# A change to a kernel

A Trainium2 kernel in raw Bass. Each change is traced through the code before it is run; then its result is given, and at the end why.

## The inputs

From the reference program:

~~~python
D_MODEL = 1024
BATCH = 1
SEQ = 256
DEPTH = 2
CHUNK = 64
EPS = 1e-6
ROPE_BASE = 10000.0
RET_HEADS = 4
RET_DIM = 128
RET_VDIM = 128
ATT_HEADS = 8
ATT_DIM = 64
ATT_LEFT_CHUNKS = 8
REL_CLIP = 128
REL_SIZE = CHUNK - 1 + REL_CLIP + 1
SB_HEADS = 16
SB_DIM = 64
SB_BLOCK = 128
N_EXPERTS = 16
N_GROUPS = 4
TOP_K = 2
D_EXPERT = 512
N_EVEN = (DEPTH + 1) // 2
N_ODD = DEPTH // 2
RET_W = RET_HEADS * RET_DIM
RET_VW = RET_HEADS * RET_VDIM
ATT_W = ATT_HEADS * ATT_DIM
EVEN_IN = 2 * RET_W + 2 * RET_VW + 3 * ATT_W
EVEN_MIX = RET_VW + ATT_W
EVEN_SPLITS = (RET_W, 2 * RET_W, 2 * RET_W + RET_VW, 2 * RET_W + 2 * RET_VW,
               2 * RET_W + 2 * RET_VW + ATT_W, 2 * RET_W + 2 * RET_VW + 2 * ATT_W)
SB_W = SB_HEADS * SB_DIM
ODD_IN = 3 * SB_W
HEAD_DIM = 64
ROPE_DIM = HEAD_DIM // 4
ROPE_THETA = 500000.0
Q_BLOCK = 128
FOX_HEADS = D_MODEL // (2 * HEAD_DIM)
NSA_HEADS = D_MODEL // (2 * HEAD_DIM)
NSA_KV_GROUPS = 2
NSA_HPG = NSA_HEADS // NSA_KV_GROUPS
def setup_inputs(seed=0):
    out = dict(first_inputs(seed))
    for name, value in second_inputs(seed + 1).items():
        if name != "x":
            out[name + "_2"] = value
    return out
def setup_inputs(seed=0):
    import zlib
    import numpy as np
    out = dict(_drawn_inputs(seed))
    spreads = {}
    factors = {'att_q_norm_g': 8.0,
     'att_k_norm_g': 3.837,
     'ev_cmp_pos_k_2': 29.431,
     'ev_cmp_pos_v_2': 4.089,
     'od_lambda_2': 8.0,
     'od_subln_g_2': 64.0,
     'att_rel_bias': 3.241}
    for name, (base, spread) in spreads.items():
        noise = np.random.default_rng([zlib.crc32(name.encode()), seed]).standard_normal(out[name].shape)
        drawn = base * np.exp(spread * noise) if base else spread * noise
        out[name] = __import__('jax').numpy.asarray(drawn.astype(out[name].dtype))
    for name, factor in factors.items():
        out[name] = (out[name] * factor).astype(out[name].dtype)
    return out
~~~

## The kernel

This version passes the check below. Parts that the changes do not touch are left out, as marked.

~~~python
import concourse.bass as bass
from concourse import mybir
from contextlib import ExitStack
import numpy as np
F32 = mybir.dt.float32
F32R = mybir.dt.float32r
I32 = mybir.dt.int32
ALU = mybir.AluOpType
ACT = mybir.ActivationFunctionType
AX = mybir.AxisListType
S, D = 256, 1024
TB = S // 128
KD = D // 128
CHUNK = 64
RET_HEADS, RET_DIM = 4, 128
ATT_HEADS = 8
HD = 64
EXPERTS, GROUPS, PER_GROUP, D_EXP = 16, 4, 4, 512
D_FF = 2816
EVEN_IN, ODD_IN, EV_IN, OD_IN = 3584, 3072, 2848, 3072
# ... lines 21 to 26 left out
NEG = -1.0e30
EPS = 1e-6
FFN_STEP = 256
# ... lines 30 to 37 stand in the diff
    def __init__(self, sem, at=0):
        self.sem, self.at, self.n = sem, at, 0
    def up(self):
        self.n += 1
        return self.sem, 1
    def now(self):
        return self.sem, self.at + self.n
class Plan:
    def __init__(self):
        self.tiles, self.chunks, self.turns, self.splits = [], [], {}, []
# ... lines 48 to 76 left out
        self.chunks.append(dict(q=len(self.chunks), tile=tile, ready=ready, evac=evac, done=self.evac[evac]))
# ... lines 78 to 83 left out
    st = {"ada": []}
# ... lines 85 to 144 left out
def build(nc, a, out):
    plan, st = make_plan()
    tiles, chunks, turns = plan.tiles, plan.chunks, plan.turns
    ctx = ExitStack()
    with ctx:
        def sb(name, shape, dt=F32):
            return ctx.enter_context(nc.sbuf_tensor(name, shape, dt))
        def sem(name):
            return ctx.enter_context(nc.semaphore(name))
# ... lines 154 to 158 left out
        NB = sb("normed", [128, TB, D])
        PR = sb("projected", [128, TB * EVEN_IN])
        QK = sb("qk_features", [128, 16, S])
        AUX = sb("aux", [128, 3072])
# ... lines 163 to 165 left out
        CS = sb("constants", [128, a["consts"].shape[1]])
        GM = sb("feature_gains", [128, 12, KD])
        MOD = sb("modulation", [128, 2, 48])
        SCL = sb("gain_times_scale", [128, 4, KD])
        ABF = sb("ada_bias_features", [128, 2, 48])
        CF = sb("c_features", [128, KD])
        AG = sb("qk_norm_gains", [128, 3])
# ... lines 173 to 176 left out
        SCR = sb("scratch", [128, 8, 384])
        ST = sb("small", [128, 320])
        VAR = sb("variance", [128, 32])
        ROOT = sb("root", [128, 32])
        RSD = sb("reciprocal_root", [128, 32])
        SS = sb("square_sums", [128, 8])
        PART = sb("partial_variance", [128, 4])
        EPS_ = sb("epsilon", [128, 1])
        WARM = sb("unused_results", [128, 40])
        KEY = sb("slot_key", [128, TB])
        CMB = sb("combine", [128, TB, PER_GROUP])
        FINI = sb("finisher", [128, TB])
# ... lines 189 to 197 left out
        ident, ones = CS[:, 0:128], CS[:, 256:384]
        before = CS[:, 128:256]
        strict = CS[:, 128:512]
        upto = CS[:, 512:640]
        after = CS[:, 640:768]
# ... lines 203 to 212 left out
        bias = AUX[:, :].rearrange("p (h n) -> p h n", h=ATT_HEADS)
        HT = QK[:, 0:8, :]
# ... lines 215 to 224 stand in the diff
        SCRF = SCR[:, :, :].rearrange("p a n -> p (a n)")
        PS = ctx.enter_context(nc.psum_tensor("banks", [128, 8, 512], F32))
        B = [PS[:, i, :] for i in range(8)]
        ADA_ON_DVE = [j for j in range(24) if j not in ADA_ON_PE]
# ... lines 229 to 234 stand in the diff
        high_ready, split_ready = sem("weights_high_ready"), sem("weights_split")
        features_high, features_split = sem("features_high_ready"), sem("features_split")
        feature_turned, ffn_rows = sem("feature_transposed"), sem("ffn_rows_ready")
# ... lines 238 to 240 left out
        copied = {"act": sem("chunk_taken_by_act"), "dve": sem("chunk_taken_by_dve")}
# ... lines 242 to 249 left out
        consts_loaded, more_loaded, late_loaded = sem("consts_loaded"), sem("more_loaded"), sem("late_loaded")
# ... lines 251 to 257 left out
        probs_copied = [sem("probs_copied_by_act"), sem("probs_copied_by_dve")]
        values_ready, out_high, out_split = sem("weighted_values"), sem("attention_out_high"), sem("attention_out_split")
# ... lines 260 to 267 stand in the diff
        ret_values, ret_squared = sem("retention_values"), sem("retention_squared")
# ... lines 269 to 300 left out
        YE = PR[:, 0:4096]
        SEL = PR[:, 4096:4352].rearrange("p (t n) -> p t n", t=TB)
# ... lines 303 to 316 left out
            return ap[:, i * size // 2:(i + 1) * size // 2]
# ... lines 318 to 324 stand in the diff
        STICKS = 8
# ... lines 326 to 347 left out
        class Pairs:
            def __init__(self, name, P=None):
                self.name, self.wide = name, name[:2] == "ca"
                self.keys = [256, 256] if self.wide else [128, 256]
                self.width = sum(self.keys)
                self.first, self.first_out, count, self.out_banks = {
# ... lines 354 to 359 stand in the diff
                kind, p, b = name[:2], i, 0
                if name == "b0" and i >= 4:
                    kind, p, b = "nsa", (i - 4) // 2, (i - 4) % 2
                elif name == "b0":
                    kind = "fox"
                d = dict(kind=kind, p=p, b=b, out=p, k=p, opens=True, closes=True, heads=[])
# ... lines 366 to 369 left out
                for e in range(2):
# ... lines 371 to 385 left out
                    if kind == "a0":
                        masks = [bias[:, h, 0:128], bias[:, h, 128:384]]
                        v = [P[:, jb, 3072 + HD * h:3072 + HD * (h + 1)] for jb in range(TB)]
                    elif kind == "ca":
                        masks = [nomask, nomask]
                        v = [MV[:, int(name[2]), jb, HD * h:HD * (h + 1)] for jb in range(TB)]
                    else:
                        masks = causal
# ... lines 394 to 424 left out
        CONSTS, MORE, LATE = 16 * 3, 16 * 8, 16 * 3
        block = ctx.enter_context(nc.Block())
# ... lines 427 to 555 left out
        def _(eng):
# ... lines 557 to 577 left out
            def features_wait(count=1):
                feats[0] += count
                eng.wait_ge(features_split, feats[0])
# ... lines 581 to 601 left out
            def turn_feature(source, k, tbs=range(TB), first=0):
                for tb in tbs:
                    block, by = source(k, tb)
                    dst = B[first + k % 4][:, tb * 128:(tb + 1) * 128]
                    if by is ident:
                        mm = eng.transpose(dst, block, ident)
                    else:
                        mm = eng.matmul(dst, block, by, start=True, stop=True)
                if tbs[-1] == TB - 1:
                    mm.then_inc(feature_turned, 1)
            def of_normed(k, tb):
                return NB[:, tb, k * 128:(k + 1) * 128], ident
# ... lines 614 to 673 left out
            def modulate_a0(x):
                j, bank = ADA_A0_ORDER[x], 6 + x % 2
                if x >= 2:
                    eng.wait_ge(mod_taken, 4 + ADA_EVEN + x - 1)
                if j not in ADA_ON_PE:
                    modulate(j, bank)
                    return
                for i, t in enumerate(st["ada"][j]):
                    loaded(t)
                    w = slot(t).rearrange("p (k n) -> p k n", k=4)
                    for k in range(4):
                        at = 4 * i + k
                        mm = eng.matmul(B[bank][:, :], CF[:, at:at + 1].to_broadcast([128, 128]), w[:, k, :],
                                        start=at == 0, stop=at == KD - 1)
                    mm.then_inc(*used.up())
# ... lines 689 to 920 left out
            P0 = pview(EVEN_IN)
            def turn_a0(x, at):
                if x >= 2:
# ... lines 924 to 931 stand in the diff
                eng.matmul(b[:, 0:256], kT[:, 0:128], qT, start=True, stop=True)
                eng.matmul(b[:, 256:384], kT[:, 128:256], qT[:, 128:256], start=True, stop=True)\
                    .then_inc(ret_scores, 1)
            def retention_values(h):
# ... lines 936 to 939 left out
                b, s_, v = B[2 + h // 2], SCR[:, h, :], (lambda jb: P0[:, jb, 1024 + 128 * h:1152 + 128 * h])
                eng.matmul(b[:, at:at + 128], s_[:, 0:128], v(0), start=True, stop=True)
                eng.matmul(b[:, at + 128:at + 256], s_[:, 128:256], v(0), start=True, stop=False)
                eng.matmul(b[:, at + 128:at + 256], s_[:, 256:384], v(1), start=False, stop=True).then_inc(ret_values, 1)
# ... lines 944 to 950 stand in the diff
                if j == 5:
# ... lines 952 to 958 left out
            def in_last_group():
                eng.wait_ge(a0_taken, 8)
                for h in range(2, RET_HEADS):
                    retention_scores(h)
            project("even_in", fresh=by_pair, between=in_even, halfway=in_last_group)
            for h in range(RET_HEADS):
# ... lines 965 to 978 stand in the diff
            project("even_out")
# ... lines 980 to 983 left out
            project("odd_in", fresh=by_pair, between=lambda j: modulation((2, 3)) if 2 <= j else None)
            eng.wait_ge(mod_taken, 20)
            P1 = pview(ODD_IN)
            eng.wait_ge(copied["act"], chunks[st["odd_in"][-1][1][-1]]["done"])
# ... lines 988 to 1166 left out
        def _(eng):
# ... lines 1168 to 1177 left out
            def splits(end):
                while at_split[0] < end:
                    s = at_split[0]
                    at_split[0] += 1
                    t = tiles[plan.splits[s]]
                    for i in range(2):
                        eng.wait_ge(w_loaded[t["slot"]][i], t["loaded"])
                        if s >= SPLITS and i == 0:
                            eng.wait_ge(weights_used, tiles[plan.splits[s - SPLITS]]["order"] + 1)
                        eng.activation(half_of(high(s), i, t["size"]), half_of(slot(t["n"]), i, t["size"]), ACT.Copy)\
                           .then_inc(high_ready, 1)
# ... lines 1189 to 1210 left out
            features = [0]
            def take_features(count, gain=lambda k: 1.0, first=0):
                for k in range(count):
                    features[0] += 1
                    eng.wait_ge(feature_turned, features[0])
                    eng.activation(HH[:, k, :], B[first + k % 4][:, 0:S], ACT.Copy, scale=gain(k)).then_inc(features_high, 1)
# ... lines 1217 to 1237 left out
            def root(width, count):
                roots[0] += 1
                eng.wait_ge(var_ready, roots[0])
                take_root(VAR, width, count)
# ... lines 1242 to 1251 left out
            def root_of(sums, part, to):
# ... lines 1253 to 1255 left out
                eng.activation(ROOT[:, to:to + 1], SS[:, sums:sums + 1], ACT.Sqrt, scale=1.0 / D,
                               bias=PART[:, part:part + 1]).then_inc(root_ready, 1)
# ... lines 1258 to 1265 left out
            def norm_new_x(done):
                for tb in range(TB):
                    for h in range(2):
                        eng.wait_ge(x_ready, done - 3 + 2 * tb + h)
                        square(JUNK[2 * tb + h], X[:, tb, h * 512:(h + 1) * 512], 4 + 2 * h + tb)
                    root_of(6 + tb, 2 + tb, 2 + tb)
            def norm_whole_x(done):
                warm(ACT.Sqrt)
                for tb in range(TB):
                    eng.wait_ge(x_ready, done - 1 + tb)
# ... lines 1276 to 1281 left out
            def norm_project(name, done):
                qs = [(q, j, tb) for j, (_, pair_) in enumerate(st[name]) for tb, q in enumerate(pair_)]
                warm(ACT.Sqrt)
                for j, (ts, _) in enumerate(st[name]):
                    splits(tiles[ts[1]]["split"] + 3)
                norm_rows(chunk_places(qs))
                norm_new_x(done)
# ... lines 1289 to 1295 stand in the diff
                        for e in range(2):
                            for tb in range(TB):
                                i = 2 * e + tb
                                eng.wait_ge(shifted, 4 * (u0 + t) + i + 1)
                                p = pairs.probs(t, e)[:, pairs.score_cols(tb)]
                                eng.activation(p, p, ACT.Exp, scale=-1.0, bias=small(SHIFT, t)[:, i:i + 1],
                                               accum_out=small(SUMS, t)[:, i:i + 1]).then_inc(probs_ready, 1)
                    if 1 <= t <= n:
                        u = u0 + t - 1
                        eng.wait_ge(probs_turned, 2 * u + 1)
                        if t >= 3 or (pairs.wide and t >= 2):
                            eng.wait_ge(values_ready, u if pairs.wide else u - 1)
                        eng.activation(pairs.turned(t - 1, 0), B[4][:, 0:pairs.width], ACT.Copy)\
                           .then_inc(probs_copied[0], 1)
                    if t >= 2 and pairs.items[t - 2]["closes"]:
                        d = pairs.items[t - 2]
                        eng.wait_ge(values_ready, u0 + t - 1)
# ... lines 1313 to 1318 stand in the diff
                    if t < n:
# ... lines 1320 to 1326 left out
                    if 1 <= t <= n:
# ... lines 1328 to 1331 left out
                        eng.activation(diff_turned_at(h), B[4 + h % 2][:, 0:384], ACT.Copy).then_inc(diff_copied, 1)
                    if t >= 3:
# ... lines 1334 to 1336 left out
                        for tb in range(TB):
                            eng.wait_ge(diff_out, 2 * h + tb + 1)
                            eng.activation(PR[:, 6144 + 128 * tb:6272 + 128 * tb], NB[:, tb, 128 * h:128 * (h + 1)], ACT.Square,
                                           accum_out=VAR[:, 8 * tb + h:8 * tb + h + 1]).then_inc(diff_squares, 1)
# ... lines 1341 to 1351 left out
            def high_gathered(G):
                eng.wait_ge(xg_taken, G * 8 + 8)
                eng.activation(XGH, XG, ACT.Copy).then_inc(xg_high, 1)
            def experts_pass(m, P, G, l, y, used_at, high_at, exact):
# ... lines 1356 to 1398 left out
                for h in range(2):
                    ins = eng.activation(YE[:, bass.ds(y * D + h * 512, 512)], B[h][:, :], ACT.Copy)
# ... lines 1401 to 1447 left out
            splits(tiles[st["even_in"][0][0][0]]["split"] + 2)
            eng.wait_ge(scales_ready, 1)
            take_turned("a0h1", feature, lambda i: (SCL[:, 0, i:i + 1], MOD[:, 0, i:i + 1]), True)
            P0 = pview(EVEN_IN)
            end = tiles[st["even_in"][-1][0][1]]["split"] + 1
            def take_a0(x, gain=1.0):
                eng.wait_ge(a0_turned, x + 1)
                eng.activation(QK[:, 2 * x:2 * x + 2, :].rearrange("p k n -> p (k n)"), B[x % 2][:, :], ACT.Copy, scale=gain)\
                    .then_inc(a0_taken, 1)
            for j, (ts, qs) in enumerate(st["even_in"]):
                at = 512 * EVEN_ORDER[j]
                splits(min(end, tiles[ts[1]]["split"] + 3))
                if j == 4:
                    root(32, HD)
# ... lines 1462 to 1477 stand in the diff
                eng.wait_ge(ret_values, 2 * (h // 2) + 2)
                for tb in range(TB):
                    at = 256 * (h % 2) + 128 * tb
                    eng.activation(P0[:, tb, 128 * h:128 * (h + 1)], B[2 + h // 2][:, at:at + 128], ACT.Square,
# ... lines 1482 to 1489 stand in the diff
            take_turned("a0h2", feature, lambda i: (SCL[:, 1, i:i + 1], MOD[:, 0, 24 + i:25 + i]))
# ... lines 1491 to 1499 left out
            for t in range(STICKS + 3):
                if t < STICKS:
                    eng.wait_ge(stick_scored, t + 1)
                    g = stick_logs_at(t)
                    eng.activation(g, stick_banks(t), ACT.Abs).then_inc(*done.up())
                    eng.wait_ge(*done.now())
                    eng.activation(g, g, ACT.Exp, scale=-1.0).then_inc(*done.up())
                    eng.wait_ge(*done.now())
                    eng.activation(g, g, ACT.Ln, bias=1.0).then_inc(stick_log, 1)
# ... lines 1509 to 1513 left out
                if 2 <= t < STICKS + 2:
                    eng.wait_ge(stick_valued, t - 1)
                    eng.activation(HH[:, t - 2, :], B[6][:, 0:S], ACT.Copy).then_inc(stick_high, 1)
# ... lines 1517 to 1528 left out
            eng.wait_ge(*((copied["act"], chunks[st["ev_in"][-1][1][-1]]["done"])))
# ... lines 1530 to 1533 left out
            eng.activation(SCR[:, 1, 0:16], SCR[:, 1, 0:16], ACT.Exp, scale=-1.0).then_inc(*done.up())
            eng.wait_ge(*done.now())
            eng.activation(SCR[:, 1, 0:16], SCR[:, 1, 0:16], ACT.Ln, bias=1.0).then_inc(*told.up())
# ... lines 1537 to 1621 left out
        def _(eng):
            vec = Count(vec_done)
            V = eng.tensor_tensor
# ... lines 1625 to 1630 left out
            def wide(ap, *shape):
                return ap.to_broadcast(list(shape))
# ... lines 1633 to 1636 left out
            def splits(end):
                while at_split[0] < end:
                    s = at_split[0]
                    at_split[0] += 1
                    n = plan.splits[s]
                    for i in range(2):
                        eng.wait_ge(high_ready, 2 * s + i + 1)
                        low_half(s, n, i, tiles[n]["size"])
# ... lines 1645 to 1668 left out
            def root(width):
                roots[0] += 1
                eng.wait_ge(root_ready, roots[0])
                eng.reciprocal(RSD[:, 0:width], ROOT[:, 0:width]).then_inc(*vec.up())
                settle()
# ... lines 1674 to 1702 left out
            def low_parts(count, gain=None, first=0):
                for k in range(count):
                    parts[0] += 1
                    eng.wait_ge(features_high, parts[0])
                    if gain is None:
                        ins = V(HL[:, k, :], B[first + k % 4][:, 0:S], HH[:, k, :].bitcast(F32), ALU.subtract)
                    else:
                        ins = eng.scalar_tensor_tensor(out=HL[:, k, :], in0=B[first + k % 4][:, 0:S], scalar=gain(k),
                                                       in1=HH[:, k, :].bitcast(F32), op0=ALU.mult, op1=ALU.subtract)
                    ins.then_inc(features_split, 1)
# ... lines 1713 to 1720 left out
            def add_normed(gain, places, done):
                seen = set()
                for i, (bank, h, tb) in enumerate(places):
# ... lines 1724 to 1727 left out
                    to = slice(h * 512, (h + 1) * 512)
                    V(NB[:, tb, to], B[bank][:, :], GB[:, gain, to], ALU.mult).then_inc(taken, 1)
                    if tb in seen:
                        root_taken(tb)
                        eng.wait_ge(taken, done - 3 + i)
                        for x in range(2):
                            to = slice(x * 512, (x + 1) * 512)
# ... lines 1735 to 1737 left out
            def diagonal(tb):
                root_taken(2 + tb)
                eng.tensor_scalar(DIAG[:, tb, :], ident, RSD[:, 2 + tb:3 + tb], None, ALU.mult).then_inc(normed, 1)
# ... lines 1741 to 1756 left out
            def rotate(v, cos, sin, half, tmp):
                x1, x2 = v[..., 0:half], v[..., half:2 * half]
# ... lines 1759 to 1761 left out
                V(x1, tmp[0], tmp[1], ALU.subtract).then_inc(*vec.up())
                V(x2, tmp[2], tmp[3], ALU.add).then_inc(*vec.up())
                settle()
            def attention(pairs, ahead=(), between=lambda t: None):
                n, u0, o0 = len(pairs.items), pairs.first, pairs.first_out
                for t in range(n + 3):
                    if 1 <= t <= n:
# ... lines 1769 to 1777 left out
                        for e in range(2):
                            for tb in range(TB):
                                p = pairs.probs(t - 1, e)[:, pairs.score_cols(tb)]
                                ins = eng.tensor_scalar(p, p, r[:, 2 * e + tb:2 * e + tb + 1], None, ALU.mult)
                            ins.then_inc(probs_scaled, 1)
                    if t < n:
                        for e in range(2):
                            eng.wait_ge(scores_ready, 2 * (u0 + t) + e + 1)
                            if t >= 2:
                                eng.wait_ge(probs_turned, 2 * (u0 + t - 2) + e + 1)
# ... lines 1788 to 1794 stand in the diff
                        eng.wait_ge(probs_turned, 2 * u + 2)
                        if t >= 3 or (pairs.wide and t >= 2):
                            eng.wait_ge(values_ready, u if pairs.wide else u - 1)
                        eng.tensor_copy(pairs.turned(t - 1, 1), B[5][:, 0:pairs.width]).then_inc(probs_copied[1], 1)
                    if t >= 3 and pairs.items[t - 3]["closes"]:
# ... lines 1800 to 1840 left out
            ada_at = [0]
            def ada_steps(count):
                for _ in range(count):
                    n, k = divmod(ada_at[0], KD)
                    if n == len(ADA_ON_DVE):
                        return
                    ada_at[0] += 1
                    j = ADA_ON_DVE[n]
                    acc, t = ada_sum(j)[1], tiles[st["ada"][j][k // 4]]
                    w = slot(t["n"]).rearrange("p (k n) -> p k n", k=4)[:, k % 4]
                    if k % 2 == 0:
                        eng.wait_ge(w_loaded[t["slot"]][k % 4 // 2], t["loaded"])
                    if k == 0:
                        if n >= 4:
                            eng.wait_ge(mod_ready, n - 1)
                        ins = eng.tensor_scalar(acc, w, CF[:, 0:1], None, ALU.mult)
                    else:
                        if k % 2 == 0:
                            eng.wait_ge(ada_summed, 4 * n + k // 2)
                        else:
                            settle()
                        ins = eng.scalar_tensor_tensor(out=acc, in0=w, scalar=CF[:, k:k + 1], in1=acc, op0=ALU.mult,
                                                       op1=ALU.add)
                    ins.then_inc(*(vec.up() if k % 2 == 0 else (ada_summed, 1)))
            ada_taken = [0]
            def ada_take(j, banks, room=None):
                l, i = j // 12, j % 12
                if j == 16:
                    eng.wait_ge(gates_loaded, 16)
                if j in ADA_ON_PE:
                    eng.wait_ge(weights_used, tiles[st["ada"][j][1]]["order"] + 1)
                else:
                    eng.wait_ge(mod_ready, ada_sum(j)[0] + 1)
                bank, to = B[banks[j % len(banks)]], MOD[:, l, 4 * i:4 * i + 4]
                ada_taken[0] += 1
                if i // 2 in (2, 5):
                    g = GB[:, int(i // 2 == 5), (i % 2) * 512:(i % 2 + 1) * 512]
                    V(g, bank[:, :], g, ALU.add).then_inc(mod_taken, 1)
                else:
                    new = bank[:, 0:4]
                    if j in ADA_ON_PE:
                        rows = lambda ap: ap.rearrange("p (i f) -> p i f", i=4)
                        V(rows(room), rows(bank), wide(ident.unsqueeze(1), 128, 4, 128), ALU.mult).then_inc(*vec.up())
                        settle()
                        eng.tensor_reduce(to, rows(room), AX.X, ALU.add).then_inc(*vec.up())
                        settle()
                        new = to
                    V(to, new, ABF[:, l, 4 * i:4 * i + 4], ALU.add).then_inc(mod_taken, 1)
                if i in (3, 9):
                    n = 2 * l + i // 6
                    eng.wait_ge(mod_taken, ada_taken[0])
                    at = 8 + 24 * (i // 6)
                    eng.scalar_tensor_tensor(out=SCL[:, n, :], in0=MOD[:, l, at:at + 8], scalar=1.0, in1=GM[:, n, :],
                                             op0=ALU.add, op1=ALU.mult).then_inc(scales_ready, 1)
# ... lines 1895 to 2075 left out
            eng.memset(FINI[:, :], 0.0).then_inc(moe["y_taken"], 1)
# ... lines 2077 to 2089 left out
            ada_steps(KD)
            for j in (1, 2, 3):
                ada_take(j, (2, 3))
            splits(tiles[st["even_in"][0][0][0]]["split"] + 2)
# ... lines 2094 to 2109 stand in the diff
                    root(32)
                    eng.wait_ge(copied["act"], chunks[st["even_in"][3][1][1]]["done"])
                    for tb in range(TB):
                        q = P0[:, tb, 2048:3072].rearrange("p (h n) -> p h n", h=16)
# ... lines 2114 to 2143 stand in the diff
            experts(0)
            norm_x()
# ... lines 2146 to 2149 left out
            eng.tensor_scalar(minus_upto, before, 1.0, None, ALU.subtract).then_inc(*vec.up())
            eng.tensor_scalar(minus_ones, ones, -1.0, None, ALU.mult).then_inc(*vec.up())
            eng.tensor_copy(stick_ident, ident).then_inc(*vec.up())
            eng.tensor_scalar(stick_mask, strict, 1.0, 2.0 ** 100, ALU.subtract, ALU.mult).then_inc(*vec.up())
            settle()
            eng.memset(FINI[:, :], 0.0).then_inc(stick_consts, 1)
            project("odd_in", tiles[st["odd_in"][-1][0][1]]["split"] + 1, in_odd, range(1, 1 + ADA_ODD))
            take_turned("a1qk", lambda i: QK[:, i, :], lambda i: (HD ** -0.5, None) if i < 8 else None)
            for t in range(STICKS + 3):
                if t >= 3:
                    eng.wait_ge(stick_high, t - 2)
                    V(HL[:, t - 3, :], B[6][:, 0:S], HH[:, t - 3, :].bitcast(F32), ALU.subtract).then_inc(stick_split, 1)
# ... lines 2162 to 2224 left out
            T = [NB[:, i // 2, (i % 2) * 512:(i % 2 + 1) * 512] for i in range(4)]
# ... lines 2226 to 2360 left out
            for i in range(2):
                V(SCR[:, i, 0:HD], lp[:, 2 * i, :], lp[:, 2 * i + 1, :], ALU.mult).then_inc(*vec.up())
# ... lines 2363 to 2368 left out
            V(LAM, VAR[:, 31:32], VAR[:, 30:31], ALU.subtract).then_inc(*vec.up())
# ... lines 2370 to 2372 left out
            eng.tensor_scalar(AG[:, 2:3], AG[:, 2:3], 1.0 - lam_init, None, ALU.mult).then_inc(*vec.up())
            settle()
            P3 = pview(OD_IN)
            eng.wait_ge(copied["act"], chunks[st["od_in"][-1][1][-1]]["done"])
            rope_heads(P3, 0, 32)
            eng.memset(FINI[:, :], 0.0).then_inc(b1_roped, 1)
# ... lines 2379 to 2382 left out
            V(nb, nb, wide(RSD[:, 0:16].unsqueeze(2), 128, 16, 128), ALU.mult).then_inc(b1_mixed, 1)
# ... lines 2384 to 2388 left out
        def _(eng):
            for dst, src in ((AG[:, :], a["qk_gains"]), (GB[:, 0:2, :], a["gate_bias"][0:2].partition_broadcast(128)),
# ... lines 2391 to 2393 left out
                eng.dma_start(dst, src).then_inc(more_loaded, 16)
# ... lines 2395 to 2424 stand in the diff
            for dst, src in ((possel[0:8], a["possel"]), (possel[64:72], a["possel"]),
# ... lines 2426 to 2436 left out
def consts_of_shapes():
    p = np.arange(128)
    f = np.float32
    lt = (p[:, None] < p[None, :]).astype(f)
# ... lines 2441 to 2447 stand in the diff
    tok = np.arange(S)
    c = np.arange(16)
    keep = ((c[None, :] * 16 + 31 <= tok[:, None]) & (c[None, :] < CMP_N)).astype(f)
    invb = (500000.0 ** (-np.arange(0, 16, 2, dtype=f) / f(16))).astype(f)
    i4 = np.arange(4)
    low = np.broadcast_to((i4[None, :] < i4[:, None]).astype(f).reshape(1, 16), (128, 16))
    rep = np.zeros((128, 128), f)
# ... lines 2455 to 2457 left out
    parts = [np.eye(128, dtype=f), lt, one, lt, le, (p[:, None] > p[None, :]).astype(f),
# ... lines 2459 to 2466 stand in the diff
    d = np.where(i // CHUNK >= j // CHUNK, 1.0, 0.0) * g[:, None, None] ** np.abs(i - j) * RET_DIM ** -0.5
    decay = np.concatenate([d[:, 0:128, :], d[:, 128:256, 128:256]], axis=2).transpose(1, 0, 2)
    possel = np.zeros((8, 8, S), f)
    negsel = np.zeros((8, 8, 128), f)
# ... lines 2471 to 2497 left out
    at = np.clip(np.arange(S)[:, None] - np.arange(S)[None, :], -(CHUNK - 1), 128) + CHUNK - 1
# ... lines 2499 to 2515 left out
~~~

## The check

Each version is built for the chip and then run in the instruction-level simulator with its race detector on. The run must end, and the outputs must be finite and agree with the reference within bounds. A version can fail by a data race, a semaphore race, a deadlock, NaN or inf, wrong values, a read of memory that it has not written, or a refusal by the build. The simulator fills memory that was never written with NaN and refuses most reads of bytes that still belong to an earlier tile.

## Change 1, to the kernel above

~~~diff
--- before.py
+++ after.py
@@ -30,8 +30,8 @@
 FFN_STEPS = D_FF // FFN_STEP
 PASSES = GROUPS
 ADA_EVEN, ADA_A0, ADA_ODD, ADA_A1 = 4, 8, 4, 4
-ADA_ON_PE = (9, 10, 12, 14)
-ADA_A0_ORDER = [8, 9, 10, 12, 11, 14, 13, 15]
+ADA_ON_PE = (10, 11, 12, 14)
+ADA_A0_ORDER = [8, 10, 9, 11, 12, 13, 14, 15]
 EVEN_ORDER = [0, 1, 4, 5, 2, 6, 3]
 PASS_TILES = 6 * PER_GROUP
 class Count:
@@ -215,10 +215,9 @@
         MEM_HT = [HT, PR[:, 2048:4096].rearrange("p (k n) -> p k n", k=KD)]
         MEM_WEIGHTS = [x.rearrange("p (k n) -> p k n", k=KD)
                  for x in (AUX[:, 0:2048], SCR[:, :, :].rearrange("p a n -> p (a n)")[:, 0:2048], QK[:, 8:16, :].rearrange("p a b -> p (a b)"), PR[:, 5120:7168])]
-        EARLY = QK[:, 8:11, :].rearrange("p a b -> p (a b)")[:, 0:640]
-        chunk_mask = EARLY[:, 0:384]
-        cos_a = EARLY[:, 384:512].rearrange("p (t n) -> p t n", t=TB)
-        sin_a = EARLY[:, 512:640].rearrange("p (t n) -> p t n", t=TB)
+        EARLY = QK[:, 8:9, :].rearrange("p a b -> p (a b)")[:, 0:256]
+        cos_a = EARLY[:, 0:128].rearrange("p (t n) -> p t n", t=TB)
+        sin_a = EARLY[:, 128:256].rearrange("p (t n) -> p t n", t=TB)
         HH, HL = [PARTS[:, 2048 * i:2048 * (i + 1)].rearrange("p (k n) -> p k n", k=KD) for i in range(2)]
         ACC = [GB[:, 2, 512 * i:512 * (i + 1)] for i in range(2)]
         FIRST_ACC = [PR[:, 4096:4608], PR[:, 4608:5120]]
@@ -229,6 +228,12 @@
         def ada_sum(j):
             n = ADA_ON_DVE.index(j)
             return n, FIRST_ACC[j - 2] if j in (2, 3) else ACC[n % 2]
+        def a0_squares(tb, j):
+            at = EVEN_IN * tb + 1536
+            return PR[:, at:at + 512] if j == 2 else SCRF[:, 1536 + 512 * tb:2048 + 512 * tb]
+        def turned_sin(tb, h):
+            at = EVEN_IN * tb + (1024, 3072)[h // 4] + 128 * (h % 4)
+            return PR[:, at:at + 128]
         def pview(n):
             return PR[:, 0:TB * n].rearrange("p (t n) -> p t n", t=TB)
         w_loaded = [[sem(f"weights_loaded{i}{h}") for h in "ab"] for i in range(RING)]
@@ -260,8 +265,7 @@
         diff_scores, diff_shifted, diff_probs = sem("diff_scores"), sem("diff_shifted"), sem("diff_probs")
         diff_joined, diff_turned, diff_copied = sem("diff_joined"), sem("diff_transposed"), sem("diff_copied")
         diff_values, diff_out, diff_squares = sem("diff_values"), sem("diff_out"), sem("diff_squares")
-        a0_turning, a0_rotated, a0_mixed = sem("a0_rotation_products"), sem("a0_rotated"), sem("a0_mixed")
-        bias_raised, bias_ready = sem("bias_raised"), sem("bias_ready")
+        a0_rotated, a0_mixed, bias_masked = sem("a0_rotated"), sem("a0_mixed"), sem("bias_masked")
         a0_squared, a0_normed = sem("a0_heads_squared"), sem("a0_heads_normed")
         a0_turned, a0_taken = sem("a0_pairs_transposed"), sem("a0_pairs_taken")
         ret_scores, ret_decayed = sem("retention_scores"), sem("retention_decayed")
@@ -318,7 +322,7 @@
         def pair(n, k):
             s = tiles[n]["split"]
             return [ap.rearrange("p (k n) -> p k n", k=k) for ap in (high(s), low(s))]
-        AHEAD = {"a0": (4, 5), "b0": (0, 1, 12), "b1": (0, 1, 8)}
+        AHEAD = {"b0": (0, 1, 12), "b1": (0, 1, 8)}
         PASS_ORDER = [("g", 0), ("u", 0), ("g", 1), ("u", 1), ("d", 0), ("g", 2), ("u", 2), ("d", 1),
                       ("g", 3), ("u", 3), ("d", 2), ("d", 3)]
         PLACE = {x: i for i, x in enumerate(PASS_ORDER)}
@@ -354,6 +358,7 @@
                     "a0": (0, 0, 4, [2, 3]), "b0": (4, 4, 12, [6, 7]), "ca0": (16, 12, 2, [6, 7]),
                     "ca1": (18, 14, 2, [6, 7])}[name]
                 self.score_sets = 1 if name == "a0" else 2
+                self.scale = 1.0 if name == "a0" else HD ** -0.5
                 self.items = [self.item(i, P) for i in range(count)]
             def item(self, i, P):
                 name = self.name
@@ -924,8 +929,13 @@
                     eng.wait_ge(a0_taken, x - 1)
                 for i in range(2):
                     for tb in range(TB):
-                        mm = eng.transpose(B[x % 2][:, i * S + tb * 128:i * S + (tb + 1) * 128],
-                                           P0[:, tb, at + i * 128:at + (i + 1) * 128], ident)
+                        dst = B[x % 2][:, i * S + tb * 128:i * S + (tb + 1) * 128]
+                        if x < 4:
+                            by_cos, by_sin = NB[:, tb, 128 * (2 * x + i):128 * (2 * x + i + 1)], turned_sin(tb, 2 * x + i)
+                            eng.matmul(dst, by_cos, ident, start=True, stop=False)
+                            mm = eng.matmul(dst, by_sin, ident, start=False, stop=True)
+                        else:
+                            mm = eng.transpose(dst, P0[:, tb, at + i * 128:at + (i + 1) * 128], ident)
                 mm.then_inc(a0_turned, 1)
             def retention_scores(h):
                 b, kT, qT = B[(2, 3, 0, 1)[h]], QK[:, 4 + h, :], QK[:, h, :]
@@ -944,7 +954,7 @@
             def in_even(j):
                 if 1 <= j <= ADA_EVEN:
                     modulation((2, 3))
-                if j == 4:
+                if j == 3:
                     eng.wait_ge(a0_rotated, 1)
                     for x in range(4):
                         turn_a0(x, 256 * x)
@@ -965,14 +975,28 @@
                 retention_values(h)
             eng.wait_ge(copied["act"], chunks[st["even_in"][5][1][1]]["done"])
             modulate_a0(0)
-            modulate_a0(1)
-            eng.wait_ge(a0_mixed, 1)
-            for k in range(RET_HEADS):
-                turn_feature(of_normed, k)
-            features_wait(RET_HEADS)
             def in_a0(t):
-                modulate_a0(2 + t)
+                if t == 0:
+                    modulate_a0(1)
+                if t == 1:
+                    modulate_a0(2)
+                    eng.wait_ge(a0_mixed, 1)
+                    for k in range(RET_HEADS):
+                        for tb in range(TB):
+                            at = S * (k % 2) + 128 * tb
+                            block, by = of_normed(k, tb)
+                            mm = eng.transpose(B[2 + k // 2][:, at:at + 128], block, by)
+                        if k % 2:
+                            mm.then_inc(feature_turned, 2)
+                    modulate_a0(3)
+                    features_wait(RET_HEADS)
+                if t == 2:
+                    modulate_a0(4)
+                if t == 3:
+                    modulate_a0(5)
+                    modulate_a0(6)
             attention(Pairs("a0", P0), in_a0)
+            modulate_a0(7)
             ada[0] += ADA_A0
             eng.wait_ge(mod_taken, 16)
             eng.wait_ge(out_split, PAIR_OUTS["a0"])
@@ -1289,7 +1313,7 @@
             def await_ask():
                 asked[0] += 1
                 eng.wait_ge(ask_act, asked[0])
-            def attention(pairs, ahead=()):
+            def attention(pairs, ahead=(), between=lambda t: None):
                 n, u0, o0 = len(pairs.items), pairs.first, pairs.first_out
                 for t in range(n + 2):
                     if t < n:
@@ -1313,6 +1337,7 @@
                         eng.activation(HH[:, d["k"], :], pairs.out_bank(d["out"])[:, 0:S], ACT.Copy).then_inc(out_high, 1)
                     if t in ahead:
                         splits(at_split[0] + 1)
+                    between(t)
             def differences(ahead):
                 n = ATT_HEADS
                 for t in range(n + 3):
@@ -1462,16 +1487,13 @@
                 for tb, q in enumerate(qs):
                     eng.wait_ge(by_name[chunks[q]["ready"][0]], chunks[q]["ready"][1])
                     if j in (2, 3):
-                        room = (1536, 3072)[j - 2]
-                        eng.activation(P0[:, tb, room:room + 512], B[4 + q % 4][:, :], ACT.Square).then_inc(a0_squared, 1)
+                        eng.activation(a0_squares(tb, j), B[4 + q % 4][:, :], ACT.Square).then_inc(a0_squared, 1)
                     eng.activation(P0[:, tb, at:at + 512], B[4 + q % 4][:, :], ACT.Silu if j == 6 else ACT.Copy)\
                         .then_inc(copied["act"], 1)
-                if j == 4:
+                if j == 3:
                     for x in range(4):
                         take_a0(x)
                 if j == 5:
-                    eng.wait_ge(more_loaded, MORE)
-                    eng.wait_ge(bias_ready, 1)
                     for x in range(4):
                         take_a0(4 + x, AG[:, x // 2:x // 2 + 1])
             for h in range(RET_HEADS):
@@ -1482,8 +1504,15 @@
                                    accum_out=VAR[:, 4 * tb + h:4 * tb + h + 1]).then_inc(ret_squared, 1)
             eng.wait_ge(ret_squared, TB * RET_HEADS)
             take_root(VAR, 8, RET_DIM)
-            take_features(RET_HEADS)
-            attention(Pairs("a0", P0), AHEAD["a0"])
+            def in_a0(t):
+                if t == 1:
+                    for k in range(RET_HEADS):
+                        features[0] += 1
+                        eng.wait_ge(feature_turned, features[0])
+                        eng.activation(HH[:, k, :], B[2 + k // 2][:, S * (k % 2):S * (k % 2 + 1)], ACT.Copy)\
+                            .then_inc(features_high, 1)
+            attention(Pairs("a0", P0), between=in_a0)
+            splits(at_split[0] + 2)
             take_project("even_out", None)
             norm_x(1)
             eng.wait_ge(scales_ready, 2)
@@ -1788,7 +1817,7 @@
                             for tb in range(TB):
                                 i, at = 2 * e + tb, pairs.score_cols(tb)
                                 eng.tensor_tensor_reduce(pairs.probs(t, e)[:, at], pairs.scores_bank(t, e)[:, at],
-                                                         pairs.items[t]["heads"][e]["masks"][tb], -(HD ** -0.5), 3.0e38,
+                                                         pairs.items[t]["heads"][e]["masks"][tb], -pairs.scale, 3.0e38,
                                                          ALU.add, ALU.min, small(SHIFT, t)[:, i:i + 1]).then_inc(shifted, 1)
                     if 1 <= t <= n:
                         u = u0 + t - 1
@@ -2094,16 +2123,33 @@
             eng.wait_ge(scales_ready, 1)
             take_turned("a0h1", feature, lambda i: (SCL[:, 0, i:i + 1], MOD[:, 0, i:i + 1]), True)
             eng.wait_ge(more_loaded, MORE)
+            eng.tensor_scalar(AG[:, 0:1], AG[:, 0:1], HD ** -0.5, None, ALU.mult).then_inc(*vec.up())
             P0 = pview(EVEN_IN)
             def in_even(j):
                 if 1 <= j <= ADA_EVEN:
                     ada_take(3 + j, (2, 3))
+                if j == 2:
+                    eng.wait_ge(copied["act"], chunks[st["even_in"][1][1][1]]["done"])
+                    eng.wait_ge(late_loaded, LATE)
+                    for tb in range(TB):
+                        v = P0[:, tb, 0:1024].rearrange("p (h n) -> p h n", h=8)
+                        cos, sin = [wide(x[:, tb].unsqueeze(1), 128, 8, 64) for x in (cos_a, sin_a)]
+                        by_cos = NB[:, tb, :].rearrange("p (h n) -> p h n", h=8)
+                        for i in range(2):
+                            V(by_cos[..., 64 * i:64 * i + 64], v[..., 64 * i:64 * i + 64], cos, ALU.mult)
+                        for i in range(2):
+                            by_sin = P0[:, tb, (1024, 3072)[i]:(1536, 3584)[i]].rearrange("p (h n) -> p h n", h=4)
+                            x = v[:, 4 * i:4 * i + 4]
+                            eng.scalar_tensor_tensor(out=by_sin[..., 0:64], in0=x[..., 64:128], scalar=-1.0, in1=sin[:, 0:4],
+                                                     op0=ALU.mult, op1=ALU.mult)
+                            ins = V(by_sin[..., 64:128], x[..., 0:64], sin[:, 0:4], ALU.mult)
+                    ins.then_inc(a0_rotated, 1)
                 if j == 3:
                     eng.wait_ge(a0_squared, 4)
-                    for x, at in enumerate((1536, 3072)):
+                    for x in range(2):
                         for tb in range(TB):
                             to = 16 * tb + 8 * x
-                            ins = eng.tensor_reduce(VAR[:, to:to + 8], P0[:, tb, at:at + 512].rearrange("p (h n) -> p h n", h=8),
+                            ins = eng.tensor_reduce(VAR[:, to:to + 8], a0_squares(tb, 2 + x).rearrange("p (h n) -> p h n", h=8),
                                                     AX.X, ALU.add)
                     ins.then_inc(var_ready, 1)
                 if j == 4:
@@ -2114,30 +2160,47 @@
                         ins = V(q, q, wide(RSD[:, 16 * tb:16 * tb + 16].unsqueeze(2), 128, 16, HD), ALU.mult)
                     ins.then_inc(a0_normed, 1)
             project("even_in", tiles[st["even_in"][-1][0][1]]["split"] + 1, in_even, range(ADA_EVEN))
-            eng.wait_ge(late_loaded, LATE)
+            eng.wait_ge(more_loaded, MORE)
+            ada_steps(KD)
             for h in range(RET_HEADS):
                 eng.wait_ge(ret_scores, h + 1)
                 V(SCR[:, h, :], B[(2, 3, 0, 1)[h]][:, 0:384], SCR[:, h, :], ALU.mult).then_inc(ret_decayed, 1)
-            ada_steps(KD)
-            root(8)
-            eng.wait_ge(copied["act"], chunks[st["even_in"][-1][1][-1]]["done"])
-            for h in range(RET_HEADS):
-                for tb in range(TB):
-                    at = 256 * (h % 2) + 128 * tb
-                    ins = eng.scalar_tensor_tensor(out=NB[:, tb, 128 * h:128 * (h + 1)], in0=B[2 + h // 2][:, at:at + 128],
-                                                   scalar=RSD[:, 4 * tb + h:4 * tb + h + 1],
-                                                   in1=P0[:, tb, 1536 + 128 * h:1664 + 128 * h], op0=ALU.mult, op1=ALU.mult)
-            ins.then_inc(a0_mixed, 1)
+            eng.wait_ge(bias_masked, 1)
             room = P0[:, 0, 512:1024]
-            ada_take(8, (6,))
-            low_parts(RET_HEADS)
-            ada_take(9, (7,), room)
-            eng.wait_ge(bias_ready, 1)
+            def take_a0(x):
+                ada_take(ADA_A0_ORDER[x], (6 + x % 2,), room)
             def in_a0(t):
-                ada_steps(min(5, 24 - (ada_at[0] - 9 * KD)))
-                if t >= 1:
-                    ada_take(ADA_A0_ORDER[1 + t], (6 + (1 + t) % 2,), room)
-            attention(Pairs("a0", P0), AHEAD["a0"], in_a0)
+                if t == 0:
+                    ada_steps(KD)
+                    root(8)
+                    eng.wait_ge(copied["act"], chunks[st["even_in"][-1][1][-1]]["done"])
+                    for h in range(RET_HEADS):
+                        for tb in range(TB):
+                            at = 256 * (h % 2) + 128 * tb
+                            ins = eng.scalar_tensor_tensor(out=NB[:, tb, 128 * h:128 * (h + 1)], in0=B[2 + h // 2][:, at:at + 128],
+                                                           scalar=RSD[:, 4 * tb + h:4 * tb + h + 1],
+                                                           in1=P0[:, tb, 1536 + 128 * h:1664 + 128 * h], op0=ALU.mult, op1=ALU.mult)
+                    ins.then_inc(a0_mixed, 1)
+                if t == 1:
+                    for x in range(3):
+                        take_a0(x)
+                    for k in range(RET_HEADS):
+                        parts[0] += 1
+                        eng.wait_ge(features_high, parts[0])
+                        V(HL[:, k, :], B[2 + k // 2][:, S * (k % 2):S * (k % 2 + 1)], HH[:, k, :].bitcast(F32), ALU.subtract)\
+                            .then_inc(features_split, 1)
+                if t == 2:
+                    take_a0(3)
+                    ada_steps(KD)
+                if t in (3, 4):
+                    take_a0(t + 1)
+                if t == 5:
+                    ada_steps(KD)
+                    take_a0(6)
+                if t == 6:
+                    take_a0(7)
+            attention(Pairs("a0", P0), (), in_a0)
+            splits(at_split[0] + 2)
             add_projected("even_out", 0)
             norm_x()
             take_turned("a0h2", feature, lambda i: (SCL[:, 1, i:i + 1], MOD[:, 0, 24 + i:25 + i]))
@@ -2395,30 +2458,10 @@
             eng.wait_ge(copied["act"], chunks[st["kv1"][1][-1]]["done"])
             for dst, src in ((bias, a["rel_bias"]), (EARLY, a["early"]), (SCR[:, 0:RET_HEADS, :], a["decay"])):
                 eng.dma_start(dst, src).then_inc(late_loaded, 16)
-            P0 = pview(EVEN_IN)
             eng.wait_ge(late_loaded, LATE)
-            eng.wait_ge(copied["act"], chunks[st["even_in"][1][1][1]]["done"])
-            turning = Count(a0_turning)
-            for tb in range(TB):
-                v = P0[:, tb, 0:1024].rearrange("p (h n) -> p h n", h=8)
-                x1, x2 = v[..., 0:64], v[..., 64:128]
-                cos, sin = [x[:, tb].unsqueeze(1).to_broadcast([128, 8, 64]) for x in (cos_a, sin_a)]
-                tmp = [NB[:, i // 2, (i % 2) * 512:(i % 2 + 1) * 512].rearrange("p (h n) -> p h n", h=8) for i in range(4)]
-                if tb:
-                    eng.wait_ge(*turning.now())
-                for dst, x, f in ((tmp[0], x1, cos), (tmp[1], x2, sin), (tmp[2], x1, sin), (tmp[3], x2, cos)):
-                    eng.tensor_tensor(dst, x, f, ALU.mult).then_inc(*turning.up())
-                eng.wait_ge(*turning.now())
-                eng.tensor_tensor(x1, tmp[0], tmp[1], ALU.subtract).then_inc(*turning.up())
-                eng.tensor_tensor(x2, tmp[2], tmp[3], ALU.add).then_inc(*turning.up())
-            eng.wait_ge(*turning.now())
-            eng.memset(FINI[:, :], 0.0).then_inc(a0_rotated, 1)
-            for h in range(ATT_HEADS):
-                eng.tensor_scalar(bias[:, h], bias[:, h], HD ** 0.5, None, ALU.mult).then_inc(bias_raised, 1)
-            for h in range(ATT_HEADS):
-                eng.wait_ge(bias_raised, h + 1)
-                ins = eng.tensor_tensor(bias[:, h], bias[:, h], chunk_mask, ALU.add)
-            ins.then_inc(bias_ready, 1)
+            for at in (CHUNK, 256 + CHUNK):
+                ins = eng.memset(bias[0:CHUNK, :, at:at + CHUNK], NEG)
+            ins.then_inc(bias_masked, 1)
             eng.wait_ge(x_ready, 4)
             eng.dma_start(GB[:, 0:2, :], a["gate_bias"][2:4].partition_broadcast(128)).then_inc(gates_loaded, 16)
             eng.wait_ge(x_ready, 8)
@@ -2441,7 +2484,6 @@
     le = (p[:, None] <= p[None, :]).astype(f)
     one = np.ones((128, 128), f)
     causal = np.where(p[None, :] <= p[:, None], 0.0, NEG).astype(f)
-    chunk0 = np.where(p[None, :] // CHUNK <= p[:, None] // CHUNK, 0.0, NEG).astype(f)
     inv = 10000.0 ** (-np.arange(0, RET_DIM, 2, dtype=f) / f(RET_DIM))
     ang = (np.arange(S, dtype=f)[:, None] * inv.astype(f)[None, :]).astype(f)
     fold = lambda t: t.reshape(TB, 128, -1).transpose(1, 0, 2).reshape(128, -1).astype(f)
@@ -2459,8 +2501,7 @@
              np.broadcast_to(p.astype(f), (128, 128)), np.zeros((128, 256), f), causal,
              (p[:, None] // 16 == np.arange(8)[None, :]).astype(f), fold(keep), fold((keep - 1.0) * f(-NEG)),
              np.broadcast_to(invb, (128, 8)), low, np.broadcast_to(i4.astype(f), (128, 4)), rep]
-    early = np.ascontiguousarray(np.concatenate([chunk0, np.zeros((128, 128), f), chunk0, fold(np.cos(ang)),
-                                                 fold(np.sin(ang))], axis=1), f)
+    early = np.ascontiguousarray(np.concatenate([fold(np.cos(ang)), fold(np.sin(ang))], axis=1), f)
     consts = np.ascontiguousarray(np.concatenate(parts, axis=1), f)
     g = 1.0 - 2.0 ** (-5.0 - np.arange(RET_HEADS))
     i, j = np.arange(S)[None, :], np.arange(S)[:, None]
~~~

### Trace

1. Hunks in order.
- ADA_ON_PE becomes (10,11,12,14), and the A0 order becomes 8,10,9,11,12,13,14,15.
- EARLY shrinks to 256 columns, and the chunk mask goes.
- `a0_squares` and `turned_sin` are new places in PR and SCR.
- Semaphores: `bias_masked` is in; the turning, raised and ready ones are out.
- AHEAD loses "a0", and Pairs gains `scale`.
- PE: `turn_a0` sums two matmuls for x<4, the turns move to j==3, the modulations are regrouped, and the mixed-feature transposes move into attention (banks 2,3).
- ACT: squares of j==3 go to SCR, the takes move to j==3, features are read from B2/B3, and two splits come after attention.
- DVE: AG[:,0] is scaled, the rotation is done at j==2, and the A0 steps are regrouped.
- GpSimd: rotation and bias arithmetic go, two memsets come.
- Host: `early` has only cos and sin.

2. Is the mask the same? The old one was `chunk0`, zeros, `chunk0`: rows 0-63 had NEG at columns 64-127 and 320-383. `for at in (CHUNK, 256 + CHUNK)` with `bias[0:CHUNK, :, at:at + CHUNK]` writes exactly those. Bias was raised by 8 and later multiplied by 1/8. Now `pairs.scale` is 1.0, and q takes 1/8 through AG[:,0:1], used for x=0,1 by `AG[:, x // 2:x // 2 + 1]`. The values agree. DVE waits `bias_masked` before the first shift. Both memsets touch partitions 0-63, so the same Q7 cores run both in turn, and the increment on the second covers the first.

3. ACT reads AG without its old `more_loaded` wait. DVE waits MORE and then writes AG with `vec.up()`. Root's `settle()` at j==4 waits that count before `a0_normed`; PE's q/k turns follow it and ACT's take waits `a0_turned`. The chain closes. EARLY lies in QK[:,8], which `take_a0(4)` overwrites after the same chain, whereas DVE read it at j==2.

4. Rotation. by_cos is [x1 cos, x2 cos] and by_sin is [-x2 sin, x1 sin]; their sum is the old pair. `sin[:, 0:4]` fits four heads. `turned_sin` for h=5, tb=1 gives 3584+3072+128=6784, inside the written P0[:,1,3072:3584]. Each 128-column region is started and stopped before the next start in that bank, so a later start clears bits that nobody needs.

5. Who else owns the by_sin bytes? P0 1024:1536 is the target of j==4 (EVEN_ORDER[4]=2) and 3072:3584 that of j==5. ACT runs `take_a0(0..3)` at the end of j==3, and `a0_turned` 4 means PE has read them, so the later copies are ordered. For tb=1, columns 4608:5120 are FIRST_ACC[1], last read for ada 3. `ada_take(3)` waited `mod_ready` before even_in. Columns 6656:7168 are memory weights, and `late_loaded` stands behind the kv1 copies. Squares of j==2 at 1536 stay apart from 1024:1536.

6. Squares of j==3 go to SCRF 1536:2560. Decay fills 4*384=1536 columns, ending at 1536. Disjoint, and the reduce waits `a0_squared` 4.

7. Does the j==3 move deadlock? PE waits `a0_rotated`, set by DVE at j==2, where the rotation itself waits for chunk j=1 and late loads. PE turn x=2 waits `a0_taken` 1, given by ACT after its j==3 copies. The old pair stood at j==4 on both sides with equal alignment. DVE's `a0_squared` wait at j==3 is met before ACT reaches the takes.

8. NB: DVE writes by_cos, PE reads it, and DVE rewrites NB at t=0. `ret_scores` lies after those turns on PE and DVE waited it, so the rewrite is safe.

9. Sums. DVE indices are j=8 as 8, 9 as 9, 13 as 10, 15 as 11. Steps: 8 before attention, 9 at t0 (needs `mod_ready` 8), 10 at t2 (needs 9, from modulate_a0(0)), 11 at t5 (needs 10, from modulate_a0(2)). PE modulates in the same order. Gates j=10,11 use the full bank, which the PE broadcast form gives. SCL at j=9 needs i=8,9, and j=8 was taken first; j=15 follows 14.

10. Waits by t. PE x=2 needs `mod_taken` 9, from DVE t=1's first take; x=3 needs 10, the second; x=4 needs 11, the third. At t=3, x=5 needs 12 (DVE t2) and x=6 needs 13 (DVE t3). x=7 needs 14 (DVE t4), and the final take at t=6 comes after it. Is PE's `between(t)` after the turns of trip t? If before, DVE's `probs_turned` wait at t=1 would block its take. The lines of PE's attention and of DVE's call are left out; no cycle shows in the printed ones.

11. Banks 2 and 3 hold retention values. DVE reads them at t0 after root(8), hence after ACT's squares. PE transposes over them after `a0_mixed`, and `features_wait` at t=1 should precede attention outputs there. Turns into B4/B5 need DVE's t=1 scaling, which stands after its wait on the last even_in copy. `feature_turned` rises 2 per bank, so ACT's waits for one and two both pass only once the bank is whole.

12. Two features now share B2. ACT's copy of k=1 may read B2 while DVE's subtract of k=0 reads B2, since `features_high` rises after k=0. The Trainium skill's PSUM page says reads against reads in one bank and quadrant collide on the chip. So the hazard is real there. In the check, two reads never change a value, and the code's guards (`ret_values` by bank, the +2) cover PE writes against reads. Whether the detector counts read pairs is not shown.

13. Splits: two at `ahead` (4,5) become two after attention, on both engines, so counts match. The plan's tile order is left out.

14. Weighing: data values, buffers and counts close. The riskiest new access is the shared B2/B3 read by ACT and DVE, ordered against PE by `mm.then_inc(feature_turned, 2)` and `features_wait(RET_HEADS)`, but not between the two readers. The next risk is the unseen place of `between`. The forecast is a pass, with a bank conflict as the main alternative.

Verdict before the run: it passes the check (chance of passing: 66 in 100).

### Result

The version failed with a data race.

~~~text
PsumBankConflict: PSUM bank conflict (core 0): DVE READ(banks) and the earlier Activation READ(banks) both use PSUM bank 2, partitions 0-31, and nothing orders them: the earlier instruction is Activation instruction #113 and engine DVE is only synchronized with Activation instructions through #112.
Prior Instruction I-7962 : ACT Activation wait:S[feature_transposed]>=2 out=[dt.float32r@features_parts_set+256:[[5120, 128], [1, 256]]] in=[dt.float32@banks_set+1280:[[4096, 128], [1, 256]], 0, 1, 0] func=ActivationFunctionType.Copy  update:S[features_high_ready]++1
Current Instruction I-10548 : DVE TensorTensor wait:S[features_high_ready]>=5 out=[dt.float32r@features_parts_set+2048:[[5120, 128], [1, 256]]] in=[dt.float32@banks_set+1024:[[4096, 128], [1, 256]], dt.float32@features_parts_set:[[5120, 128], [1, 256]]] op=AluOpType.subtract  update:S[features_split]++1
~~~

## Trying a fix

Step 12 found this fault. Activation #113 is the `k=1` copy (`feature_transposed`>=2); the DVE subtract with `features_high_ready`>=5 is `k=0`, ordered only through #112. Both read bank 2. The subtract must wait for the pair's second copy, 6; bank 3 needs 8 likewise.

~~~diff
--- before.py
+++ after.py
@@ -2187,5 +2187,5 @@
                     for k in range(RET_HEADS):
                         parts[0] += 1
-                        eng.wait_ge(features_high, parts[0])
+                        eng.wait_ge(features_high, parts[0] + 1 - k % 2)
                         V(HL[:, k, :], B[2 + k // 2][:, S * (k % 2):S * (k % 2 + 1)], HH[:, k, :].bitcast(F32), ALU.subtract)\
                             .then_inc(features_split, 1)
~~~

The waits become 6, 6, 8, 8, so both ACT copies of a bank end before DVE reads it. No cycle arises, because `feature_turned` rises by two and lets ACT make both copies without DVE. `features_split` keeps its count, so `features_wait(RET_HEADS)` still covers the reads before PE reuses the banks. The remaining risk is a later fault that the first one hid, likely around the left-out attention lines or the split order. Chance of passing: 80 in 100.

The patched version passed the check.

The pass confirms that the readers of banks 2 and 3 are ordered and that no further fault shows in the check; the patched version was not run on a chip. The patch cures the fault. It gives up only the start of each bank's first subtract before that bank's second copy, which was the conflict itself. The order could also be made on ACT's side, by raising `features_high` only after a bank's second copy.

## Why change 1 failed

The rule that decides the case goes by bank and 32-partition quadrant, not by column: the Trainium skill's PSUM page counts a ScalarE read against a VectorE read as a collision, even at disjoint columns. In the passing kernel `B[first + k % 4]` gave each of the four features its own bank, so one increment per feature was enough.

A chip would be harmed when the reads overlap: the page reports `PSUM_COLLISION` and mostly wrong data for the two readers. This kernel was not run on a chip.

The trace in hindsight. Step 12 found the exact pair and then drew the wrong conclusion from two remarks: "In the check, two reads never change a value" and "Whether the detector counts read pairs is not shown". Neither remark supports a pass. It tested the pair as a question about values, although the check fails a version for a data race as well as for wrong values, and the page it cites counts the pair as an error.

Its appeal to `ret_values` and the +2 on `feature_turned` covers only PE against the readers. Step 14 admitted that nothing orders the two readers, and still forecast a pass.

The printed lines decided it: each ACT copy ends in `.then_inc(features_high, 1)`, and DVE's wait followed `parts[0]` one by one, so DVE was released after half the bank. The patched version changes that wait alone.

The addresses, accumulator indices and `mod_taken` values of steps 4, 5, 9 and 10 hold.

To carry over. When a change packs several pieces into one PSUM bank that had a bank each, check that a per-piece semaphore does not release a second engine's read while the first engine is still reading the next piece. Two reads by ScalarE and VectorE in one bank and quadrant need an order, even at disjoint columns.
